# Pairwise seven-product scheme extended to every middle chunk pair of the FFN, with accumulating Pool DMAs for part of the weight sums

A Trainium2 kernel in Tile, reviewed for correctness before it was run.

## The reference

~~~python
import jax, jax.numpy as jnp
from jax import lax
import numpy as np
D_MODEL = 1024
BATCH = 1
SEQ = 256
DEPTH = 2
HEAD_DIM = 64
A_GROUPS = 4
A_CHUNK = 128
A_GROUP_DIM = 128
A_WIDTH = A_GROUPS * A_GROUP_DIM
B_PATTERNS = ((128, 1), (512, 4), (2048, 16))
B_GROUPS = len(B_PATTERNS)
B_HEADS_PER_GROUP = 4
B_WIDTH = B_GROUPS * B_HEADS_PER_GROUP * HEAD_DIM
B_OUT = B_HEADS_PER_GROUP * HEAD_DIM
B_QBLOCK = 128
C_HEADS = 8
C_WIDTH = C_HEADS * HEAD_DIM
C_QBLOCK = 128
N_BRANCH = 3
SPLIT_A = 2 * A_WIDTH
SPLIT_B = SPLIT_A + 3 * B_WIDTH
SPLIT_C = SPLIT_B + 3 * C_WIDTH
IN_COLS = SPLIT_C + N_BRANCH * D_MODEL
D_FF = 2816
EPS = 1e-6
kernel_name = "hybrid_gated_gmlp_dilated_stickbreaking_block"
def rms_norm(x, g):
    xf = x.astype(jnp.float32)
    y = xf * lax.rsqrt(jnp.mean(xf * xf, axis=-1, keepdims=True) + EPS)
    return (y * g.astype(jnp.float32)).astype(x.dtype)
def layer_norm(x, g, b):
    xf = x.astype(jnp.float32)
    mu = jnp.mean(xf, axis=-1, keepdims=True)
    xc = xf - mu
    y = xc * lax.rsqrt(jnp.mean(xc * xc, axis=-1, keepdims=True) + EPS)
    return (y * g.astype(jnp.float32) + b.astype(jnp.float32)).astype(x.dtype)
def swiglu(h, wi, wo):
    gate, up = jnp.split(h @ wi, 2, axis=-1)
    return (jax.nn.silu(gate) * up) @ wo
def chunked_spatial_gating(z, ln_g, ln_b, w_s, b_s):
    u, v = jnp.split(z, 2, axis=-1)
    v = layer_norm(v, ln_g, ln_b)
    bsz, s = v.shape[0], v.shape[1]
    n_chunks = s // A_CHUNK
    v = v.reshape(bsz, n_chunks, A_CHUNK, A_GROUPS, A_GROUP_DIM)
    causal = jnp.tril(jnp.ones((A_CHUNK, A_CHUNK), dtype=bool))
    w = jnp.where(causal, w_s, 0)
    sv = jnp.einsum('gts,bcsgd->bctgd', w, v) + b_s.T[:, :, None]
    return u * sv.reshape(bsz, s, A_WIDTH)
def dilated_attention(q, k, v):
    bsz, s = q.shape[0], q.shape[1]
    n_blocks = s // B_QBLOCK
    scale = HEAD_DIM ** -0.5
    q_blocks = q.reshape(bsz, n_blocks, B_QBLOCK, B_GROUPS, B_HEADS_PER_GROUP, HEAD_DIM).swapaxes(0, 1)
    starts = jnp.arange(n_blocks) * B_QBLOCK
    def block(args):
        q_blk, start = args
        t = start + jnp.arange(B_QBLOCK)
        outs, maxes, sums = [], [], []
        for g, (window, dil) in enumerate(B_PATTERNS):
            n_keys = window // dil + 1
            idx = t[:, None] - dil * jnp.arange(n_keys)[None, :]
            valid = idx >= 0
            idx = jnp.maximum(idx, 0)
            kg = k[:, :, g][:, idx]
            vg = v[:, :, g][:, idx]
            sc = jnp.einsum('bthd,btjhd->bhtj', q_blk[:, :, g], kg).astype(jnp.float32) * scale
            sc = jnp.where(valid[None, None], sc, -jnp.inf)
            m = jnp.max(sc, axis=-1, keepdims=True)
            p = jnp.exp(sc - m)
            l = jnp.sum(p, axis=-1, keepdims=True)
            o = jnp.einsum('bhtj,btjhd->bhtd', p, vg.astype(jnp.float32)) / l
            outs.append(o)
            maxes.append(m)
            sums.append(l)
        m_all = jnp.stack(maxes)
        wts = jnp.stack(sums) * jnp.exp(m_all - jnp.max(m_all, axis=0, keepdims=True))
        out = jnp.sum(wts * jnp.stack(outs), axis=0) / jnp.sum(wts, axis=0)
        return out.transpose(0, 2, 1, 3).astype(q.dtype)
    out = lax.map(block, (q_blocks, starts))
    return out.swapaxes(0, 1).reshape(bsz, s, B_OUT)
def stick_breaking_attention(q, k, v):
    bsz, s = q.shape[0], q.shape[1]
    n_blocks = s // C_QBLOCK
    scale = HEAD_DIM ** -0.5
    q_blocks = q.reshape(bsz, n_blocks, C_QBLOCK, C_HEADS, HEAD_DIM).swapaxes(0, 1)
    starts = jnp.arange(n_blocks) * C_QBLOCK
    kpos = jnp.arange(s)
    v32 = v.astype(jnp.float32)
    def block(args):
        q_blk, start = args
        t = start + jnp.arange(C_QBLOCK)
        z = jnp.einsum('bthd,bshd->bhts', q_blk, k).astype(jnp.float32) * scale
        causal = kpos[None, :] < t[:, None]
        log_one_minus = jnp.where(causal, jax.nn.log_sigmoid(-z), 0.0)
        after = lax.cumsum(log_one_minus, axis=3, reverse=True) - log_one_minus
        a = jnp.where(causal, jnp.exp(jax.nn.log_sigmoid(z) + after), 0.0)
        o = jnp.einsum('bhts,bshd->bthd', a, v32)
        return o.astype(q.dtype)
    out = lax.map(block, (q_blocks, starts))
    return out.swapaxes(0, 1).reshape(bsz, s, C_WIDTH)
def hybrid_mixer(h, w_in, a_ln_g, a_ln_b, a_ws, a_bs, w_pa, w_pb, w_pc, w_o):
    bsz, s = h.shape[0], h.shape[1]
    proj = h @ w_in
    za, qkv_b, qkv_c, gate_pre = jnp.split(proj, [SPLIT_A, SPLIT_B, SPLIT_C], axis=-1)
    y_a = chunked_spatial_gating(jax.nn.gelu(za), a_ln_g, a_ln_b, a_ws, a_bs)
    qb, kb, vb = [t.reshape(bsz, s, B_GROUPS, B_HEADS_PER_GROUP, HEAD_DIM)
                  for t in jnp.split(qkv_b, 3, axis=-1)]
    y_b = dilated_attention(qb, kb, vb)
    qc, kc, vc = [t.reshape(bsz, s, C_HEADS, HEAD_DIM) for t in jnp.split(qkv_c, 3, axis=-1)]
    y_c = stick_breaking_attention(qc, kc, vc)
    g_a, g_b, g_c = jnp.split(jax.nn.sigmoid(gate_pre), 3, axis=-1)
    merged = g_a * (y_a @ w_pa) + g_b * (y_b @ w_pb) + g_c * (y_c @ w_pc)
    return merged @ w_o
def setup_inputs(seed: int = 0) -> dict:
    key = jax.random.key(seed)
    ks = jax.random.split(key, 24)
    f32 = jnp.float32
    def dense(k, fan_in, fan_out):
        return jax.random.normal(k, (DEPTH, fan_in, fan_out), f32) * fan_in ** -0.5
    def gain(k, n):
        return 1.0 + 0.01 * jax.random.normal(k, (DEPTH, n), f32)
    return {
        "x": jax.random.normal(ks[0], (BATCH, SEQ, D_MODEL), f32),
        "ffn1_pre_g": gain(ks[1], D_MODEL),
        "ffn1_wi": dense(ks[2], D_MODEL, 2 * D_FF),
        "ffn1_wo": dense(ks[3], D_FF, D_MODEL),
        "ffn1_post_g": gain(ks[4], D_MODEL),
        "mix_pre_g": gain(ks[5], D_MODEL),
        "w_in": dense(ks[6], D_MODEL, IN_COLS),
        "a_ln_g": gain(ks[7], A_WIDTH),
        "a_ln_b": 0.01 * jax.random.normal(ks[8], (DEPTH, A_WIDTH), f32),
        "a_ws": jax.random.normal(ks[9], (DEPTH, A_GROUPS, A_CHUNK, A_CHUNK), f32) * A_CHUNK ** -0.5,
        "a_bs": 1.0 + 0.01 * jax.random.normal(ks[10], (DEPTH, A_GROUPS, A_CHUNK), f32),
        "w_pa": dense(ks[11], A_WIDTH, D_MODEL),
        "w_pb": dense(ks[12], B_OUT, D_MODEL),
        "w_pc": dense(ks[13], C_WIDTH, D_MODEL),
        "w_o": dense(ks[14], D_MODEL, D_MODEL),
        "mix_post_g": gain(ks[15], D_MODEL),
        "ffn2_pre_g": gain(ks[16], D_MODEL),
        "ffn2_wi": dense(ks[17], D_MODEL, 2 * D_FF),
        "ffn2_wo": dense(ks[18], D_FF, D_MODEL),
        "ffn2_post_g": gain(ks[19], D_MODEL),
    }
def reference(x, ffn1_pre_g, ffn1_wi, ffn1_wo, ffn1_post_g, mix_pre_g, w_in, a_ln_g, a_ln_b,
              a_ws, a_bs, w_pa, w_pb, w_pc, w_o, mix_post_g, ffn2_pre_g, ffn2_wi, ffn2_wo,
              ffn2_post_g):
    for l in range(DEPTH):
        h = rms_norm(x, ffn1_pre_g[l])
        x = x + 0.5 * rms_norm(swiglu(h, ffn1_wi[l], ffn1_wo[l]), ffn1_post_g[l])
        h = rms_norm(x, mix_pre_g[l])
        y = hybrid_mixer(h, w_in[l], a_ln_g[l], a_ln_b[l], a_ws[l], a_bs[l],
                         w_pa[l], w_pb[l], w_pc[l], w_o[l])
        x = x + rms_norm(y, mix_post_g[l])
        h = rms_norm(x, ffn2_pre_g[l])
        x = x + 0.5 * rms_norm(swiglu(h, ffn2_wi[l], ffn2_wo[l]), ffn2_post_g[l])
    return x
_first_inputs = setup_inputs
def setup_inputs(seed=0):
    import zlib
    import numpy as np
    out = dict(_first_inputs(seed))
    spreads = {}
    factors = {'ffn1_pre_g': 5.431,
     'ffn1_post_g': 8.0,
     'mix_pre_g': 4.333,
     'a_ln_g': 8.0,
     'a_ln_b': 8.0,
     'a_bs': 8.0,
     'mix_post_g': 5.567,
     'ffn2_pre_g': 8.0,
     'ffn2_post_g': 8.0}
    for name, (base, spread) in spreads.items():
        noise = np.random.default_rng([zlib.crc32(name.encode()), seed]).standard_normal(out[name].shape)
        drawn = base * np.exp(spread * noise) if base else spread * noise
        out[name] = __import__('jax').numpy.asarray(drawn.astype(out[name].dtype))
    for name, factor in factors.items():
        out[name] = (out[name] * factor).astype(out[name].dtype)
    return out
_narrow_inputs = setup_inputs
def setup_inputs(seed=0):
    out = dict(_narrow_inputs(seed))
    wider = {'a_ln_g': 8.83,
     'a_ln_b': 9.02,
     'a_bs': 6.19,
     'mix_post_g': 4.34,
     'ffn2_pre_g': 5.66,
     'ffn2_post_g': 8.03}
    for name, times in wider.items():
        mean = out[name].mean()
        out[name] = (mean + times * (out[name] - mean)).astype(out[name].dtype)
    return out
_drawn_inputs = setup_inputs
def setup_inputs(seed=0):
    import zlib
    import numpy as np
    out = dict(_drawn_inputs(seed))
    spreads = {}
    factors = {}
    for name, (base, spread) in spreads.items():
        noise = np.random.default_rng([zlib.crc32(name.encode()), seed]).standard_normal(out[name].shape)
        drawn = base * np.exp(spread * noise) if base else spread * noise
        out[name] = __import__('jax').numpy.asarray(drawn.astype(out[name].dtype))
    for name, factor in factors.items():
        out[name] = (out[name] * factor).astype(out[name].dtype)
    return out
~~~

## The kernel before

This version passed the check below.

~~~python
import numpy as np
import heapq
import concourse.bass as bass
import concourse.tile as tile
from concourse import mybir
from concourse._compat import with_exitstack
from concourse.masks import make_identity
F32 = mybir.dt.float32
F32R = mybir.dt.float32r
BF16 = mybir.dt.bfloat16
AF = mybir.ActivationFunctionType
ALU = mybir.AluOpType
P = 128
DM = 1024
SEQ = 256
DEPTH = 2
DFF = 2816
NT = 2
KD = 8
NCH = DFF // 256
HD = 64
EPS = 1e-6
NEG = -1.0e30
UNITS = 106
QUADS = (4, 8)
NOSYNC = mybir.DependencyInfo(mybir.DependencyClass.NoSync, mybir.DependencyReason.DATA)
HOT = 60
HOT2 = 60
HF = (slice(0, 512), slice(512, 1024))
def f32(ap):
    return ap.bitcast(F32)
class Flag:
    on = False
class Clock:
    def __init__(self):
        self.now, self.ev, self.n, self.busy = 0.0, [], 0, False
    def start(self, co, delay=0.0):
        self.n += 1
        heapq.heappush(self.ev, (self.now + delay, self.n, co))
    def tick(self):
        if self.busy:
            return
        self.busy = True
        while self.ev and self.ev[0][0] <= self.now:
            co = heapq.heappop(self.ev)[2]
            try:
                self.start(co, next(co))
            except StopIteration:
                pass
        self.busy = False
    def pe(self, us):
        self.now += us
        self.tick()
    def until(self, cond):
        while not cond():
            assert self.ev
            self.now = max(self.now, self.ev[0][0])
            self.tick()
@with_exitstack
def trunk(ctx, tc, x, wpk, gains, lnp, wst, bst, consts, out, depth=DEPTH):
    nc = tc.nc
    V, S, G, T = nc.vector, nc.scalar, nc.gpsimd, nc.tensor
    ck = Clock()
    cp = ctx.enter_context(tc.tile_pool(name="cp", bufs=1))
    rp = ctx.enter_context(tc.tile_pool(name="rp", bufs=2))
    sp = ctx.enter_context(tc.tile_pool(name="sp", bufs=4))
    psc = ctx.enter_context(tc.tile_pool(name="psc", bufs=4, space=bass.MemoryType.PSUM))
    pmm = ctx.enter_context(tc.tile_pool(name="pmm", bufs=2, space=bass.MemoryType.PSUM))
    ptr = ctx.enter_context(tc.tile_pool(name="ptr", bufs=2, space=bass.MemoryType.PSUM))
    cnt = [0]
    def nm(s):
        cnt[0] += 1
        return f"{s}_{cnt[0]}"
    def sc_tile(n):
        return psc.tile([P, 512], F32, tag="sc", name=nm(n))
    def tr_tile(n):
        return ptr.tile([P, 512], F32, tag="tr", name=nm(n))
    def w3_tile(n):
        return sp.tile([P, 768], F32, tag="w3", name=nm(n), bufs=4)
    NU = UNITS * depth
    RING = 8
    raws, halves, place = {}, {}, {}
    st_ = {"dma": 0, "pos": 0, "ring": 0, "free": RING}
    lastdma = [None]
    def load(dst, src):
        i = nc.sync.dma_start(dst, src)
        if lastdma[0] is not None:
            tc.add_manual_dep(i.ins, lastdma[0].ins.name, NOSYNC, reason="load order")
        lastdma[0] = i
    class Quad:
        def __init__(self, f, *u):
            self.ffn, (self.u11, self.u21, self.u12, self.u22) = f, u
            self.t1 = False
    plan = []
    for l in range(depth):
        for st0, qj in ((0, QUADS), (33, None), (73, QUADS)):
            b = UNITS * l + st0
            if qj is None:
                plan += [("w", b + i) for i in range(40)]
                continue
            def c(j, q):
                return b + (2 * j if j < 2 else 3 * j - 1 if j < NCH - 1 else 28) + q
            def w(j):
                return b + (4 + 3 * j if j < NCH - 3 else j + 22)
            plan += [("w", c(j, q)) for j in range(2) for q in range(2)]
            for j in range(2, NCH - 1, 2):
                if j in qj:
                    k = Quad({}, c(j, 0), c(j, 1), c(j + 1, 0), c(j + 1, 1))
                    if j != qj[0]:
                        k.ffn, k.prev = last.ffn, last
                    else:
                        k.prev = None
                    last = k
                    plan += [("B11", k), ("T2", k), ("w", w(j - 2)), ("B21", k), ("T3", k), ("T1", k),
                             ("w", w(j - 1)), ("T4", k), ("B22", k)]
                else:
                    for i in (j, j + 1):
                        plan += [("w", w(i - 2)), ("w", c(i, 0)), ("w", c(i, 1))]
            plan += [("w", c(NCH - 1, q)) for q in range(2)] + [("w", w(NCH - 3 + i)) for i in range(3)]
    NI = len(plan)
    WQ = (slice(0, 1024), slice(1024, 2048))
    done, raw = set(), {}
    def loader():
        ring = []
        def stream(key, u, first=False):
            while len(ring) >= 2 and ring[-2] not in done:
                yield
            ring.append(key)
            t = rp.tile([P, 2048], F32, tag="raw", name=f"raw{u}", bufs=2)
            raw[key] = [t[:, c] for c in WQ]
            for c in WQ if first else (slice(0, 2048),):
                load(t[:, c], wpk[u][:, c])
        for n, (kind, k) in enumerate(plan):
            if kind == "w":
                yield from stream(n, k, n == 0)
            elif kind == "B11":
                while k.prev and not k.prev.t1:
                    yield
                f = k.ffn
                if not f:
                    for t in "ab":
                        f[t] = [sp.tile([P, 1024], F32, tag="q4", name=nm("w" + t), bufs=9) for _ in WQ]
                raw[n] = f["a"]
                for t, u in ((f["a"], k.u11), (f["b"], k.u12)):
                    for q, c in enumerate(WQ):
                        load(t[q], wpk[u][:, c])
                yield from stream(k, k.u22)
            elif kind in ("B21", "B22"):
                yield from stream(n, k.u21 if kind == "B21" else k.u22)
            yield
    ld = loader()
    def ready(n, kind, k):
        if kind[0] == "T":
            raw[n] = k.ffn[{"T1": "a", "T2": "f", "T3": "b", "T4": "f"}[kind]]
        return n in raw and (kind != "B11" or k in raw)
    def splitter():
        for n, (kind, k) in enumerate(plan):
            while not ready(n, kind, k):
                next(ld)
            halves[n] = []
            for q in range(2):
                gate = place.get(n)
                while st_["free"] <= 0 if gate is None else not gate.on:
                    yield 0.2
                    gate = place.get(n)
                if gate is not None:
                    h = sp.tile([P, 1024], F32R, tag="q4", name=f"hi{n}_{q}", bufs=9)
                    lo = sp.tile([P, 1024], F32R, tag="q4", name=f"lo{n}_{q}", bufs=9)
                else:
                    st_["free"] -= 1
                    h = rp.tile([P, 1024], F32R, tag="hi", name=f"hi{n}_{q}", bufs=RING)
                    lo = rp.tile([P, 1024], F32R, tag="lo", name=f"lo{n}_{q}", bufs=RING)
                r = raw[n][q]
                S.copy(h, r)
                V.tensor_sub(lo, r, f32(h))
                halves[n].append((h, lo))
                yield 1.2
            if kind == "B11":
                f = k.ffn
                if "f" not in f:
                    f["f"] = [sp.tile([P, 1024], F32, tag="xn", name=nm("wf"), bufs=2) for _ in WQ]
                for q in range(2):
                    V.tensor_add(f["a"][q], f["a"][q], f["b"][q])
                    V.tensor_add(f["f"][q], f["a"][q], raw[k][q])
                    yield 1.2
            elif kind == "T2":
                for q in range(2):
                    V.tensor_add(k.ffn["b"][q], k.ffn["b"][q], raw[k][q])
                    yield 0.6
                done.add(k)
            elif kind == "B21":
                for q in range(2):
                    V.tensor_add(k.ffn["f"][q], k.ffn["f"][q], raw[n][q])
                    yield 0.6
            elif kind == "T1":
                k.t1 = True
            done.add(n)
            for _ in range(3):
                next(ld, None)
    def wcols(u, c, n):
        h, lo = halves[u][c // 1024]
        c %= 1024
        return h[:, c:c + n], lo[:, c:c + n]
    def take(n):
        u0 = st_["pos"]
        st_["pos"] += n
        return list(range(u0, u0 + n))
    def have(u, q):
        ck.until(lambda: u in halves and len(halves[u]) > q)
    def release(u):
        if u not in place:
            st_["free"] += 1
    ident = cp.tile([P, P], F32, tag="ident", name="ident")
    make_identity(nc, ident)
    mh = cp.tile([P, 1], F32, tag="mh", name="mh")
    G.memset(mh, -0.5)
    xs = [cp.tile([P, DM], F32, tag=f"x{tt}", name=f"x{tt}") for tt in range(NT)]
    gl = {}
    def gain(i):
        if i not in gl and i < 6 * depth:
            t = sp.tile([P, DM], F32, tag="gain", name=f"gain{i}", bufs=2)
            load(t, gains[i:i + 1, :].broadcast_to([P, DM]))
            gl[i] = t
        return gl.get(i)
    load(xs[0], x[0:P, :])
    gain(0)
    next(ld)
    load(xs[1], x[P:SEQ, :])
    next(ld)
    mB_ = cp.tile([P, 1152], BF16, tag="mB", name="mB")
    mB = [mB_[:, 768:1152], mB_[:, 0:768]]
    uo = cp.tile([P, 256], F32R, tag="uo", name="uo")
    nU, nO = uo[:, 0:P], uo[:, P:256]
    mC = cp.tile([P, 384], F32, tag="mC", name="mC")
    def load_consts():
        a = w3_tile("cst")
        load(a, consts[:, 0:768])
        V.tensor_copy(mB_[:, 0:768], a)
        a = w3_tile("cst")
        load(a[:, 0:640], consts[:, 768:1408])
        V.tensor_copy(mB_[:, 768:1152], a[:, 0:384])
        V.tensor_copy(uo, a[:, 384:640])
        load(mC, consts[:, 1408:1792])
    hh = cp.tile([P, NT, KD, P], F32R, tag="hh", name="hh")
    hl = cp.tile([P, NT, KD, P], F32R, tag="hl", name="hl")
    hready = [None, None]
    lastpow = [None]
    def rstd_of(s0, s1, mul=1.0):
        r = sp.tile([P, 2], F32, tag="st", name=nm("rs"), bufs=4)
        e = EPS / (mul * mul)
        if s1 is None:
            i = G.tensor_scalar(r[:, 0:1], s0, e, None, op0=ALU.add)
        else:
            i = G.tensor_scalar(r[:, 0:1], s0, s1, e, op0=ALU.add, op1=ALU.add)
        if lastpow[0] is not None:
            tc.add_manual_dep(i.ins, lastpow[0].ins.name, NOSYNC, reason="Pool order")
        lastpow[0] = G.tensor_tensor(r[:, 1:2], r[:, 0:1], mh, op=ALU.pow)
        return r[:, 1:2]
    lasthi = [None]
    def hilo(h_out, l_out, src):
        with tc.high_priority(offset=HOT2):
            lasthi[0] = S.copy(h_out, src)
            V.tensor_sub(l_out, src, f32(h_out))
    def to_T(src, tt, k0, n, h_dst, l_dst):
        tr = tr_tile("tr")
        for k in range(n):
            T.transpose(tr[:, k * P:(k + 1) * P], src[:, k * P:(k + 1) * P], ident)
        ck.pe(0.108 * n)
        v = tr[:, 0:n * P].rearrange("p (k t) -> p k t", t=P)
        hilo(h_dst[:, tt, k0:k0 + n, :], l_dst[:, tt, k0:k0 + n, :], v)
    def prenorm(tt, gi, flag, st=None):
        xn = sp.tile([P, DM], F32, tag="xn", name=nm("xn"), bufs=2)
        st = sp.tile([P, 2], F32, tag="ss", name=nm("ss"), bufs=4)
        for i, h in enumerate(HF):
            with tc.high_priority(offset=HOT):
                q = S.activation(xn[:, h], xs[tt][:, h], AF.Square, scale=DM ** -0.5, accum_out=st[:, i:i + 1])
                if gi == 0 and tt == 1:
                    tc.add_manual_dep(q.ins, lasthi[0].ins.name, NOSYNC, reason="first tile first")
            if i == 0:
                yield 0.6
        r = rstd_of(st[:, 0:1], st[:, 1:2])
        yield 1.7
        gn = gain(gi)
        with tc.high_priority(offset=HOT):
            for h in HF:
                V.scalar_tensor_tensor(xn[:, h], xs[tt][:, h], r, gn[:, h], op0=ALU.mult, op1=ALU.mult)
        yield 1.0
        for i, h in enumerate(HF):
            to_T(xn[:, h], tt, 4 * i, 4, hh, hl)
            yield 0.7
        flag.on = True
    def post_half(acc, yn, st, i, gi, mul):
        gn = gain(gi)
        sq = w3_tile("sq")[:, 0:512]
        with tc.high_priority(offset=HOT):
            S.activation(sq, acc[i], AF.Square, scale=DM ** -0.5 / mul, accum_out=st[:, i:i + 1])
            V.tensor_mul(yn[:, HF[i]], acc[i], gn[:, HF[i]])
    def chain(tt, gi, acc, yn, st, mul, nxt):
        post_half(acc, yn, st, 1, gi, mul)
        r = rstd_of(st[:, 0:1], st[:, 1:2], mul)
        yield 1.5
        for i, h in enumerate(HF):
            with tc.high_priority(offset=HOT):
                V.scalar_tensor_tensor(xs[tt][:, h], yn[:, h], r, xs[tt][:, h], op0=ALU.mult, op1=ALU.add)
            if nxt is None:
                nc.sync.dma_start(out[tt * P:(tt + 1) * P, h], xs[tt][:, h])
        yield 0.7
        if nxt is not None:
            f = Flag()
            hready[tt] = f
            yield from prenorm(tt, nxt, f)
    def mm3(o, ah, al, bh, bl, first, stop, n=512, go_on=False):
        T.matmul(o, ah, bh, start=first, stop=False, skip_group_check=go_on)
        T.matmul(o, ah, bl, start=False, stop=False, skip_group_check=go_on)
        T.matmul(o, al, bh, start=False, stop=stop, skip_group_check=go_on)
        ck.pe(3 * (n / 2400 + 0.003))
    def chunk512(us, tt, rel):
        ck.until(lambda: hready[tt].on)
        ps = pmm.tile([P, 512], F32, tag="mm", name=nm("mm"))
        for k in range(KD):
            u = us[k // 4]
            have(u, k % 4 // 2)
            h, l = wcols(u, (k % 4) * 512, 512)
            mm3(ps, hh[:, tt, k, :], hl[:, tt, k, :], h, l, k == 0, k == KD - 1)
            if rel and k % 2:
                release(u)
        return ps
    def kunit(acc, unit, ah, al, tt, k0, ks, ktot, rel, half_done=None):
        order = [(k, hf) for hf in range(2) for k in range(2)] if half_done else \
                [(k, hf) for k in range(2) for hf in range(2)]
        for i, (k, hf) in enumerate(order):
            have(unit, k)
            h, l = wcols(unit, k * 1024 + hf * 512, 512)
            mm3(acc[hf], ah[:, tt, k0 + k, :], al[:, tt, k0 + k, :], h, l,
                ks + k == 0, ks + k == ktot - 1)
            if half_done and i == 1:
                half_done()
            if rel and (i in (2, 3) if half_done else i % 2):
                release(unit)
    def finish(tt, gi, acc, unit, ah, al, k0, ks, ktot, rel, mul, nxt):
        yn = sp.tile([P, DM], F32, tag="xn", name=nm("yn"), bufs=2)
        st = sp.tile([P, 2], F32, tag="ss", name=nm("ss"), bufs=4)
        kunit(acc, unit, ah, al, tt, k0, ks, ktot, rel, lambda: post_half(acc, yn, st, 0, gi, mul))
        co = chain(tt, gi, acc, yn, st, mul, nxt)
        ck.start(co, 0.2)
        ck.tick()
    def ffn(gi, nxt, first):
        acc = [None, None]
        gT, gf = {}, {}
        always = Flag()
        always.on = True
        for i in (32 + 3 * len(QUADS), 33 + 3 * len(QUADS)):
            place[st_["pos"] + i] = always
        def wi(us, j, tt, rel):
            ps = chunk512(us, tt, rel)
            if tt == 0:
                t = sp.tile([P, 2, NT, 2, P], F32R, tag="t4", name=nm("gT"), bufs=5)
                gT[j] = (t[:, 0], t[:, 1])
            f = gf[j, tt] = Flag()
            def co():
                sg = w3_tile("sg")
                S.activation(sg[:, 0:256], ps[:, 0:256], AF.Silu)
                V.tensor_mul(sg[:, 0:256], ps[:, 256:512], sg[:, 0:256])
                yield 4.5 if (j, tt) == (0, 0) else 2.0
                to_T(sg, tt, 0, 2, *gT[j])
                yield 1.0
                f.on = True
            c = co()
            ck.start(c, 0.2)
        def wo(unit, j, tt, rel):
            ck.until(lambda: gf[j, tt].on)
            if acc[tt] is None:
                acc[tt] = [sc_tile("acc"), sc_tile("acc")]
            if j == NCH - 1:
                finish(tt, gi + 1, acc[tt], unit, *gT[j], 0, 2 * j, 2 * NCH, rel, 0.5, nxt)
            else:
                kunit(acc[tt], unit, *gT[j], tt, 0, 2 * j, 2 * NCH, rel)
        def out(ps_a, ps_b, j, tt, sg):
            if j not in gT:
                t = sp.tile([P, 2, NT, 2, P], F32R, tag="t4", name=nm("gT"), bufs=5)
                gT[j] = (t[:, 0], t[:, 1])
            f = gf[j, tt] = Flag()
            def co():
                S.activation(sg, ps_a, AF.Silu)
                V.tensor_mul(sg, ps_b, sg)
                yield 2.0
                to_T(sg, tt, 0, 2, *gT[j])
                yield 1.0
                f.on = True
            ck.start(co(), 0.2)
        def sums(ss):
            def full(tt, k):
                t = w3_tile("sA")[:, 0:512].rearrange("p (k t) -> p k t", t=P)
                V.tensor_add(t, f32(hh[:, tt, k:k + 4, :]), f32(hl[:, tt, k:k + 4, :]))
                return t
            def split(a):
                o = sp.tile([P, 2, 4, P], F32R, tag="q4", name=nm("sA"), bufs=9)
                S.copy(o[:, 0], a)
                V.tensor_sub(o[:, 1], a, f32(o[:, 0]))
                ss.append(o)
            t, s1 = full(1, 0), full(1, 4)
            yield 1.5
            V.tensor_sub(s1, t, s1)
            split(s1)
            s2 = full(0, 0)
            yield 2.2
            V.tensor_sub(t, s2, t)
            V.tensor_sub(s2, s1, s2)
            split(s2)
            yield 2.2
            split(t)
            s4 = full(0, 4)
            yield 2.2
            V.tensor_add(s4, s4, s2)
            split(s4)
        def prod(ps, ah, al, it, first):
            for k in range(4):
                have(it, k // 2)
                h, l = wcols(it, k * 512, 512)
                mm3(ps, ah[:, k, :], al[:, k, :], h, l, first and k == 0, k == 3, go_on=not first)
                if k % 2:
                    release(it)
        def pair7(j, ss):
            ck.until(lambda: len(ss) == 4)
            s1, s2, s3, s4 = [(t[:, 0], t[:, 1]) for t in ss]
            def A(tt, k):
                return hh[:, tt, k:k + 4, :], hl[:, tt, k:k + 4, :]
            u = sp.tile([P, 3, 512], F32, tag="vB", name=nm("u"), bufs=1)
            p1, u2, u3 = u[:, 0], u[:, 1], u[:, 2]
            def mm():
                return pmm.tile([P, 512], F32, tag="mm", name=nm("mm"))
            def post(o, a, b, op):
                with tc.high_priority(offset=HOT):
                    V.tensor_tensor(o, a, b, op=op)
            def wo2(i):
                o = take(1)[0]
                wo(o, i, 0, False)
                wo(o, i, 1, True)
            def chunk(jj, tt, a, b, op):
                c = w3_tile("cc")
                post(c[:, 0:512], a, b, op)
                out(c[:, 0:256], c[:, 256:512], jj, tt, c[:, 0:256])
            b0, b1 = mm(), mm()
            prod(b0, *A(0, 0), take(1)[0], True)
            S.copy(p1, b0)
            prod(b1, *s2, take(1)[0], True)
            post(u2, b1, p1, ALU.add)
            wo2(j - 2)
            prod(b0, *A(0, 4), take(1)[0], False)
            out(b0[:, 0:256], b0[:, 256:512], j, 0, w3_tile("sg")[:, 0:256])
            prod(b1, *s3, take(1)[0], False)
            post(u3, b1, p1, ALU.add)
            b0 = mm()
            prod(b0, *s1, take(1)[0], True)
            chunk(j + 1, 1, b0, u3, ALU.subtract)
            wo2(j - 1)
            b1 = mm()
            prod(b1, *A(1, 4), take(1)[0], True)
            chunk(j, 1, b1, u3, ALU.add)
            prod(b0, *s4, take(1)[0], False)
            chunk(j + 1, 0, b0, u2, ALU.subtract)
        ss = []
        ua, ub = take(2), take(2)
        order = ((ua, 0, 0), (ua, 0, 1), (ub, 1, 0), (ub, 1, 1)) if first else \
                ((ua, 0, 0), (ub, 1, 0), (ua, 0, 1), (ub, 1, 1))
        for w, j, tt in order:
            wi(w, j, tt, tt == 1)
        ck.start(sums(ss), 0.2)
        for j in range(2, NCH - 1):
            if j == 4:
                if first:
                    load_consts()
                gain(gi + 1)
                gain(gi + 2)
            if j // 2 * 2 in QUADS:
                if j % 2 == 0:
                    pair7(j, ss)
                continue
            uo = take(1)[0]
            wo(uo, j - 2, 0, False)
            wo(uo, j - 2, 1, True)
            us = take(2)
            wi(us, j, 0, False)
            wi(us, j, 1, True)
        us, uo = take(2), take(3)
        for tt in range(NT):
            wi(us, NCH - 1, tt, tt == 1)
            for i in range(3):
                wo(uo[i], NCH - 3 + i, tt, tt == 1)
    def mixer(l, gi, nxt):
        def big(n):
            return sp.tile([P, 1024], F32, tag="q4", name=nm(n), bufs=9)
        ln = sp.tile([P, 2, 512], F32, tag="t4", name=nm("ln"), bufs=5)
        for i in range(2):
            load(ln[:, i, :], lnp[l, i:i + 1, :].broadcast_to([P, 512]))
        ws = sp.tile([P, 4, P], F32, tag="ws", name=nm("ws"), bufs=1)
        load(ws, wst[l].rearrange("p (g t) -> p g t", g=4))
        G.affine_select(out=ws, in_=ws, pattern=[[0, 4], [1, P]], compare_op=ALU.is_ge,
                        fill=0.0, base=0, channel_multiplier=-1)
        bs = sp.tile([P, 4], F32, tag="bs", name=nm("bs"), bufs=1)
        load(bs, bst[l])
        def yt(n):
            return tuple(sp.tile([P, NT, n, P], F32R, tag="t4", name=nm("yT"), bufs=5) for _ in range(2))
        yT = {"A": yt(4)}
        t = sp.tile([P, 2, NT, 2, P], F32R, tag="t4", name=nm("yT"), bufs=5)
        yT["B"] = (t[:, 0], t[:, 1])
        yT["C"] = yt(4)
        u_ = big("u").rearrange("p (t c) -> p t c", t=2)
        v_ = big("v").rearrange("p (t c) -> p t c", t=2)
        yA = [Flag(), Flag()]
        last_gelu = [None]
        def branchA(tt, ps):
            last_gelu[0] = S.activation(v_[:, tt, :], ps, AF.Gelu_apprx_tanh)
            yield 1.0
            v = v_[:, tt, :]
            st = sp.tile([P, 8], F32, tag="bn", name=nm("bn"), bufs=2)
            V.bn_stats(st[:, 0:6], v)
            V.bn_aggr(st[:, 6:8], st[:, 0:6])
            r = rstd_of(st[:, 7:8], None)
            yield 2.2
            V.tensor_scalar(v, v, st[:, 6:7], r, op0=ALU.subtract, op1=ALU.mult)
            V.tensor_mul(v, v, ln[:, 0, :])
            V.tensor_add(v, v, ln[:, 1, :])
            yield 6.0
            tr = tr_tile("sv")
            for g in range(4):
                T.matmul(tr[:, g * P:(g + 1) * P], ws[:, g, :], v[:, g * P:(g + 1) * P],
                         start=True, stop=True)
            ck.pe(0.87)
            yield 0.2
            for g in range(4):
                sl = slice(g * P, (g + 1) * P)
                V.scalar_tensor_tensor(u_[:, tt, sl], tr[:, sl], bs[:, g:g + 1], u_[:, tt, sl],
                                       op0=ALU.add, op1=ALU.mult)
            yield 3.0
            to_T(u_[:, tt, :], tt, 0, 4, *yT["A"])
            yA[tt].on = True
        ua, ub = take(2), take(2)
        for tt in range(NT):
            ps = chunk512(ua, tt, tt == 1)
            S.activation(u_[:, tt, :], ps, AF.Gelu_apprx_tanh)
            ps = chunk512(ub, tt, tt == 1)
            ck.start(branchA(tt, ps), 0.2)
        def qk(us, qscale):
            t = big("qk").rearrange("p (c t) -> p c t", c=4)
            for half in range(2):
                ps = sc_tile("qk")
                for cb in (2 * half, 2 * half + 1):
                    o = ps[:, (cb % 2) * 256:(cb % 2) * 256 + 256].rearrange("p (t c) -> p t c", t=2)
                    for k in range(KD):
                        have(us[k // 4], k % 4 // 2)
                        h, lo = wcols(us[k // 4], (k % 4) * 512 + cb * P, P)
                        mm3(o, h, lo, hh[:, :, k, :], hl[:, :, k, :], k == 0, k == KD - 1, 256)
                        if cb == 3 and k % 2:
                            release(us[k // 4])
                q = ps.rearrange("p (c t) -> p c t", c=2)
                if half:
                    S.copy(t[:, 2:4, :], q)
                elif qscale == 1.0:
                    V.tensor_copy(t[:, 0:2, :], q)
                else:
                    V.tensor_scalar(t[:, 0:2, :], q, qscale, None, op0=ALU.mult)
            return t
        qkB = [qk(take(2), 1.0) for _ in range(3)]
        ck.until(lambda: last_gelu[0] is not None)
        pre = S.preload_act_table_set("natural_log_exp_and_others")
        tc.add_manual_dep(pre.ins, last_gelu[0].ins.name, NOSYNC, reason="table order")
        vB = sp.tile([P, NT, 768], F32, tag="vB", name=nm("vB"), bufs=1)
        us = take(2)
        for tt in range(NT):
            S.copy(vB[:, tt, 0:512], chunk512(us, tt, tt == 1))
        u = take(1)[0]
        for tt in range(NT):
            ps = pmm.tile([P, 512], F32, tag="mm", name=nm("mmv"))
            for k in range(KD):
                have(u, k // 4)
                h, lo = wcols(u, k * 256, 256)
                mm3(ps[:, 0:256], hh[:, tt, k, :], hl[:, tt, k, :], h, lo, k == 0, k == KD - 1, 256)
                if tt == 1 and k % 4 == 3:
                    release(u)
            S.copy(vB[:, tt, 512:768], ps[:, 0:256])
        acts = []
        def act(*a, **k):
            i = S.activation(*a, **k)
            if not acts:
                tc.add_manual_dep(i.ins, pre.ins.name, NOSYNC, reason="table order")
            acts.append(i)
        doneB, doneC = Flag(), Flag()
        def softmax(scs, tt):
            w = 384 * (tt + 1)
            p = w3_tile("pB")[:, 0:w]
            st = sp.tile([P, 5], F32, tag="stB", name=nm("stB"), bufs=4)
            c = 0
            for i, sc in enumerate(scs):
                n = sc.shape[-1]
                V.tensor_tensor_reduce(out=p[:, c:c + n], in0=sc, in1=mB[tt][:, c:c + n], scale=HD ** -0.5,
                                       scalar=st[:, 0:1] if i else NEG, op0=ALU.add, op1=ALU.max,
                                       accum_out=st[:, i:i + 1])
                c += n
            i = len(scs) - 1
            G.tensor_scalar(st[:, 2:3], st[:, i:i + 1], -1.0, None, op0=ALU.mult)
            yield 0.5 + w * 0.00105
            act(p, p, AF.Exp, bias=st[:, 2:3], accum_out=st[:, 3:4])
            yield 0.5 + w * 0.00085
            V.reciprocal(st[:, 4:5], st[:, 3:4])
            V.tensor_scalar(p, p, st[:, 4:5], None, op0=ALU.mult)
            yield 0.4 + w * 0.0006
            return p
        def transp3(p, step, dst, on_act):
            tr = tr_tile("trB")
            for g in range(3):
                T.transpose(tr[:, g * P:(g + 1) * P], p[:, g * step:g * step + P], ident)
            ck.pe(0.33)
            src = tr[:, 0:384].rearrange("p (g t) -> p g t", g=3)
            if on_act:
                S.copy(dst, src)
            else:
                V.tensor_copy(dst, src)
        def branchB():
            for pr in range(2):
                rs = [slice(64 * r, 64 * r + 64) for r in range(2)]
                s0 = [sc_tile("s0B") for _ in range(2)]
                for g in range(3):
                    for r in range(2):
                        T.matmul(s0[r][:, g * P:g * P + P], qkB[g][rs[r], pr, 0:P], qkB[g][rs[r], 2 + pr, 0:P],
                                 start=True, stop=True)
                ck.pe(0.66)
                pa, p0 = [], []
                for r in range(2):
                    p = yield from softmax([s0[r][:, 0:384]], 0)
                    t = w3_tile("paB").rearrange("p (g t) -> p g t", g=3)
                    transp3(p, P, t[:, :, 0:P], True)
                    pa.append(t)
                s1 = [[sc_tile("s1B"), tr_tile("s1B")[:, 0:256]] for _ in range(2)]
                for g in range(3):
                    for r in range(2):
                        T.matmul(s1[r][g // 2][:, g % 2 * 256:g % 2 * 256 + 256], qkB[g][rs[r], pr, P:256],
                                 qkB[g][rs[r], 2 + pr, :], start=True, stop=True)
                ck.pe(1.3)
                pb = w3_tile("pbB").rearrange("p (r g t) -> p r g t", r=2, g=3)
                for r in range(2):
                    p = yield from softmax(s1[r], 1)
                    transp3(p, 256, pa[r][:, :, P:256], True)
                    transp3(p[:, P:], 256, pb[:, r], False)
                    yield 0.5
                yield 0.5
                av = tr_tile("avB")
                for g in range(3):
                    for r in range(2):
                        c = (g * 4 + 2 * pr + r) * HD
                        T.matmul(av[rs[r], 0:256], vB[:, 0, c:c + HD], pa[r][:, g, :], start=g == 0, stop=False)
                for g in range(3):
                    for r in range(2):
                        c = (g * 4 + 2 * pr + r) * HD
                        T.matmul(av[rs[r], P:256], vB[:, 1, c:c + HD], pb[:, r, g, :], start=False, stop=g == 2)
                ck.pe(1.95)
                hilo(yT["B"][0][:, :, pr, :], yT["B"][1][:, :, pr, :],
                     av[:, 0:256].rearrange("p (t c) -> p t c", t=2))
                yield 1.0
            doneB.on = True
        def branchC():
            for hp in range(4):
                qt, pp = qkC[hp // 2], hp % 2
                zp = [sc_tile("z"), sc_tile("z")]
                for r in range(2):
                    rs = slice(64 * r, 64 * r + 64)
                    T.matmul(zp[r][:, 0:256], qt[rs, 2 + pp, 0:P], qt[rs, pp, :], start=True, stop=True)
                    T.matmul(zp[r][:, 256:384], qt[rs, 2 + pp, P:256], qt[rs, pp, P:256],
                             start=True, stop=True)
                ck.pe(1.3)
                yield 0.2
                z = sp.tile([P, 768], F32, tag="xn", name=nm("zC"), bufs=2).rearrange("p (r c) -> p r c", r=2)
                e = sp.tile([P, 768], F32, tag="xn", name=nm("eC"), bufs=2).rearrange("p (r c) -> p r c", r=2)
                for r in range(2):
                    V.tensor_add(z[:, r, :], zp[r][:, 0:384], mC)
                yield 1.1
                act(e, z, AF.Abs)
                yield 0.8
                act(e, e, AF.Exp, scale=-1.0)
                yield 0.8
                act(e, e, AF.Ln, bias=1.0)
                yield 1.2
                V.scalar_tensor_tensor(e, z, 0.0, e, op0=ALU.max, op1=ALU.add)
                yield 1.2
                sh = sp.tile([P, 2, 384], F32R, tag="sh", name=nm("sh"), bufs=1)
                sl = sp.tile([P, 2, 384], F32R, tag="sl", name=nm("sl"), bufs=1)
                hilo(sh, sl, e)
                yield 1.2
                cu = [sc_tile("cu").rearrange("p (r t) -> p r t", r=2),
                      sc_tile("cu")[:, 0:256].rearrange("p (r t) -> p r t", r=2)]
                T.matmul(cu[0], nU, sh[:, :, 0:256], start=True, stop=False)
                T.matmul(cu[0], nU, sl[:, :, 0:256], start=False, stop=False)
                T.matmul(cu[0][:, :, P:256], nO, sh[:, :, 256:384], start=False, stop=False)
                T.matmul(cu[0][:, :, P:256], nO, sl[:, :, 256:384], start=False, stop=True)
                T.matmul(cu[1], nU, sh[:, :, 256:384], start=True, stop=False)
                T.matmul(cu[1], nU, sl[:, :, 256:384], start=False, stop=True)
                ck.pe(0.87)
                yield 0.2
                V.tensor_add(z[:, :, 0:256], cu[0], z[:, :, 0:256])
                V.tensor_add(z[:, :, 256:384], cu[1], z[:, :, 256:384])
                yield 1.1
                act(e, z, AF.Exp)
                yield 1.2
                av = tr_tile("avC")
                for r in range(2):
                    rs = slice(64 * r, 64 * r + 64)
                    c = slice((2 * hp + r) * HD, (2 * hp + r + 1) * HD)
                    T.matmul(av[rs, 0:256], vC[:, 0, c], e[:, r, 0:256], start=True, stop=False)
                    T.matmul(av[rs, P:256], vC[:, 1, c], e[:, r, 256:384], start=False, stop=True)
                ck.pe(1.3)
                hilo(yT["C"][0][:, :, hp, :], yT["C"][1][:, :, hp, :],
                     av[:, 0:256].rearrange("p (t c) -> p t c", t=2))
                yield 0.5
            doneC.on = True
        qkC = [qk(take(2), HD ** -0.5) for _ in range(2)]
        ck.start(branchB(), 1.0)
        vC = big("vC").rearrange("p (t c) -> p t c", t=2)
        us = take(2)
        for tt in range(NT):
            S.copy(vC[:, tt, :], chunk512(us, tt, tt == 1))
        ck.start(branchC(), 1.0)
        gt = []
        gain(gi + 1)
        gain(gi + 2)
        for c in range(6):
            us = take(2)
            t = big("gate").rearrange("p (t c) -> p t c", t=2)
            for tt in range(NT):
                ps = chunk512(us, tt, tt == 1)
                if tt:
                    S.copy(t[:, tt, :], ps)
                else:
                    V.tensor_copy(t[:, tt, :], ps)
            gt.append(t)
        ck.until(lambda: doneB.on and doneC.on and yA[0].on and yA[1].on)
        for c in range(6):
            i = S.activation(gt[c], gt[c], AF.Sigmoid)
            tc.add_manual_dep(i.ins, acts[-1].ins.name, NOSYNC, reason="table order")
        m = [big("mg"), big("mg")]
        spare = [Flag(), Flag()]
        for i in range(2):
            place[st_["pos"] + 9 + i] = spare[i]
        def mT(tt, f):
            yield 1.4
            for i in range(2):
                to_T(m[tt][:, HF[i]], tt, 4 * i, 4, hh, hl)
                yield 1.2
            f.on = True
            spare[1].on = spare[1].on or tt == 1
        for bi, (b, n) in enumerate((("A", 2), ("B", 1), ("C", 2))):
            us = take(n)
            for tt in range(NT):
                acc = [sc_tile("pj"), sc_tile("pj")]
                def merge(hf):
                    g = gt[2 * bi + hf][:, tt, :]
                    o = m[tt][:, HF[hf]]
                    if bi == 0:
                        V.tensor_mul(o, acc[hf], g)
                    else:
                        V.tensor_mul(g, acc[hf], g)
                        V.tensor_add(o, o, g)
                for j, u in enumerate(us):
                    kunit(acc, u, *yT[b], tt, 2 * j, 2 * j, 2 * n, tt == 1,
                          (lambda: merge(0)) if j == n - 1 else None)
                merge(1)
                if bi == 2:
                    f = Flag()
                    hready[tt] = f
                    ck.start(mT(tt, f), 0.5)
            if bi == 1:
                spare[0].on = True
        us = take(4)
        for tt in range(NT):
            f = hready[tt]
            ck.until(lambda: f.on)
            acc = [sc_tile("wo"), sc_tile("wo")]
            for j in range(3):
                kunit(acc, us[j], hh, hl, tt, 2 * j, 2 * j, KD, tt == 1)
            finish(tt, gi + 1, acc, us[3], hh, hl, 6, 6, KD, tt == 1, 1.0, nxt)
    ck.start(splitter(), 7.0)
    for tt in range(NT):
        hready[tt] = Flag()
        co = prenorm(tt, 0, hready[tt])
        ck.start(co, 4.0 + 6 * tt)
    warm = tr_tile("warm")
    for i in range(10):
        T.matmul(warm[:, 0:P], ident, ident, start=True, stop=True)
    for l in range(depth):
        b = 6 * l
        ffn(b, b + 2, l == 0)
        mixer(l, b + 2, b + 4)
        ffn(b + 4, b + 6 if l + 1 < depth else None, False)
    while ck.ev:
        ck.until(lambda: not ck.ev)
def pack(inp):
    units = []
    def put_cols(w):
        for q in range(2):
            units.append(w[512 * q:512 * q + 512].reshape(4, P, 512).transpose(1, 0, 2).reshape(P, 2048))
    def put_rows(w):
        for q in range(w.shape[0] // 256):
            units.append(w[256 * q:256 * q + 256].reshape(2, P, 1024).transpose(1, 0, 2).reshape(P, 2048))
    def ffn(wi, wo):
        def c(j):
            put_cols(np.concatenate([wi[:, 256 * j:256 * j + 256], wi[:, DFF + 256 * j:DFF + 256 * j + 256]], 1))
        def o(j):
            put_rows(wo[256 * j:256 * j + 256])
        c(0)
        c(1)
        for j in range(2, NCH - 1):
            o(j - 2)
            c(j)
        c(NCH - 1)
        for j in range(NCH - 3, NCH):
            o(j)
    for l in range(DEPTH):
        ffn(inp["ffn1_wi"][l], inp["ffn1_wo"][l])
        w = inp["w_in"][l]
        put_cols(w[:, 0:512])
        put_cols(w[:, 512:1024])
        q, k, v = 1024, 1024 + 768, 1024 + 1536
        for g in range(3):
            put_cols(np.concatenate([w[:, q + 256 * g:q + 256 * g + 256], w[:, k + 256 * g:k + 256 * g + 256]], 1))
        put_cols(w[:, v:v + 512])
        units.append(w[:, v + 512:v + 768].reshape(8, P, 256).transpose(1, 0, 2).reshape(P, 2048))
        q, k, v = 3328, 3328 + 512, 3328 + 1024
        for g in range(2):
            put_cols(np.concatenate([w[:, q + 256 * g:q + 256 * g + 256], w[:, k + 256 * g:k + 256 * g + 256]], 1))
        put_cols(w[:, v:v + 512])
        for c in range(6):
            put_cols(w[:, 4864 + 512 * c:4864 + 512 * c + 512])
        put_rows(inp["w_pa"][l])
        put_rows(inp["w_pb"][l])
        put_rows(inp["w_pc"][l])
        put_rows(inp["w_o"][l])
        ffn(inp["ffn2_wi"][l], inp["ffn2_wo"][l])
    assert len(units) == UNITS * DEPTH
    return np.ascontiguousarray(np.stack(units))
def const_block():
    t = np.arange(P)[:, None]
    c = np.zeros((P, 1792), np.float32)
    for tt, o in ((1, 0), (0, 768)):
        n = (tt + 1) * P
        s = np.arange(n)[None, :]
        d = t + tt * P - s
        ok = [(d >= 0) & (d <= 128), (d >= 0) & (d % 4 == 0), (d >= 0) & (d % 16 == 0)]
        c[:, o:o + 3 * n] = np.where(np.concatenate(ok, 1), 0.0, NEG)
    j = np.arange(P)[None, :]
    c[:, 1152:1280] = np.where(t >= j, -1.0, 0.0)
    c[:, 1280:1408] = -1.0
    c[:, 1408:1536] = np.where(t < j, 0.0, NEG)
    c[:, 1664:1792] = c[:, 1408:1536]
    return c
def kernel(**inputs):
    import concourse.bacc as bacc
    from concourse.bass_utils import run_bass_kernel_spmd
    inp = {k: np.asarray(v) for k, v in inputs.items()}
    gains = np.stack([inp[n][l] for l in range(DEPTH) for n in
                      ("ffn1_pre_g", "ffn1_post_g", "mix_pre_g", "mix_post_g", "ffn2_pre_g", "ffn2_post_g")])
    arrays = {
        "x": np.ascontiguousarray(inp["x"].reshape(SEQ, DM)),
        "wpk": pack(inp),
        "gains": np.ascontiguousarray(gains),
        "lnp": np.ascontiguousarray(np.stack([inp["a_ln_g"], inp["a_ln_b"]], 1)),
        "wst": np.ascontiguousarray(inp["a_ws"].transpose(0, 3, 1, 2).reshape(DEPTH, P, 512)),
        "bst": np.ascontiguousarray(inp["a_bs"].transpose(0, 2, 1)),
        "consts": const_block(),
    }
    nc = bacc.Bacc("TRN2", target_bir_lowering=False, num_devices=1)
    args = [nc.dram_tensor(n, a.shape, F32, kind="ExternalInput").ap() for n, a in arrays.items()]
    out = nc.dram_tensor("out", (SEQ, DM), F32, kind="ExternalOutput").ap()
    with tile.TileContext(nc) as tc:
        trunk(tc, *args, out)
    r = run_bass_kernel_spmd(nc, [arrays], core_ids=[0])
    return r.results[0]["out"].reshape(1, SEQ, DM)
~~~

## The change

The FFN computes pairs of 256-wide chunks with seven half-size products instead of eight. This version applies that to all four middle pairs, `QUADS = (2, 4, 6, 8)`, to save more TensorE time. To pay for the extra weight sums, the B12+B22 and B11+B12 additions move from VectorE to accumulating DMAs on the GpSimd queue, and the separate staging of the B22 unit through the raw ring is dropped. The sums that feed T1 to T4 are meant to stay the same.

~~~diff
--- before.py
+++ after.py
@@ -21,9 +21,9 @@
 HD = 64
 EPS = 1e-6
 NEG = -1.0e30
 UNITS = 106
-QUADS = (4, 8)
+QUADS = (2, 4, 6, 8)
 NOSYNC = mybir.DependencyInfo(mybir.DependencyClass.NoSync, mybir.DependencyReason.DATA)
 HOT = 60
 HOT2 = 60
 HF = (slice(0, 512), slice(512, 1024))
@@ -143,17 +143,18 @@
                 raw[n] = f["a"]
                 for t, u in ((f["a"], k.u11), (f["b"], k.u12)):
                     for q, c in enumerate(WQ):
                         load(t[q], wpk[u][:, c])
-                yield from stream(k, k.u22)
+                for q, c in enumerate(WQ):
+                    nc.gpsimd.dma_start(f["b"][q], wpk[k.u22][:, c], accum_op=ALU.add)
             elif kind in ("B21", "B22"):
                 yield from stream(n, k.u21 if kind == "B21" else k.u22)
             yield
     ld = loader()
     def ready(n, kind, k):
         if kind[0] == "T":
             raw[n] = k.ffn[{"T1": "a", "T2": "f", "T3": "b", "T4": "f"}[kind]]
-        return n in raw and (kind != "B11" or k in raw)
+        return n in raw
     def splitter():
         for n, (kind, k) in enumerate(plan):
             while not ready(n, kind, k):
                 next(ld)
@@ -178,17 +179,12 @@
             if kind == "B11":
                 f = k.ffn
                 if "f" not in f:
                     f["f"] = [sp.tile([P, 1024], F32, tag="xn", name=nm("wf"), bufs=2) for _ in WQ]
-                for q in range(2):
-                    V.tensor_add(f["a"][q], f["a"][q], f["b"][q])
-                    V.tensor_add(f["f"][q], f["a"][q], raw[k][q])
-                    yield 1.2
-            elif kind == "T2":
-                for q in range(2):
-                    V.tensor_add(k.ffn["b"][q], k.ffn["b"][q], raw[k][q])
+                for q, c in enumerate(WQ):
+                    V.tensor_add(f["f"][q], f["a"][q], f["b"][q])
+                    nc.gpsimd.dma_start(f["a"][q], wpk[k.u12][:, c], accum_op=ALU.add)
                     yield 0.6
-                done.add(k)
             elif kind == "B21":
                 for q in range(2):
                     V.tensor_add(k.ffn["f"][q], k.ffn["f"][q], raw[n][q])
                     yield 0.6
~~~

## The check

The check is the build for the chip, then a run in the instruction-level simulator with its race detector on. The run must end, and the outputs must be finite and agree with the reference within bounds. The ways it can end:

A. it passes
B. a data race: two accesses to the same memory (SBUF, PSUM or DRAM) that nothing orders, a PSUM bank conflict among them
C. a semaphore race: a wait that different increments can meet, or an increment or clear that is not ordered with a wait and can change what the wait sees
D. deadlock or hang: instructions wait on each other for ever, whether the build finds the cycle, the simulator stops, or the run times out
E. NaN or inf turns up in an output or on the way
F. wrong values: finite, but they differ from the reference by more than the check allows
G. a read of memory that was never written or still holds another tile's data, or an access out of bounds
H. the build refuses the kernel: no space, an operand or instruction that the hardware rules do not allow, or a check of the builder such as low-precision accumulation
I. the chip stops the program with an error

## The review, before the run

**Algebra.**
- The loader leaves a=B11 and b=B12, then adds B22 into b by DMA.
- At B11, `V.tensor_add(f["f"][q], f["a"][q], f["b"][q])` gives B11+B12+B22, and the second DMA turns a into B11+B12.
- T2, T3, T1 and T4 therefore receive the same sums as before.

**Accumulating DMAs.** They are issued from GpSimd, which the Trainium skill's DMA page requires for accumulation. Tile sees write after write on b. On a it sees the split's reads and the `tensor_add` before the DMA write. Reuse by the next quad is traced only after `k.prev.t1`. No race found.

**Counts.**
- A quad has 9 plan items, and `pair7` takes 7+2=9.
- An FFN is 4+36+2+3=45, so `32 + 3 * len(QUADS)` gives 44 and 45: the last unit and the next section's first.
- Removing `k` from the loader ring leaves no wait on a key that is never done.

**PSUM and `gT`.** `b0`/`b1` and the one `u` buffer are unchanged within a pair. Across consecutive pairs, each last reader is traced before the next first write. At most four `gT` tiles are live, against five slots.

**Least trusted: tag `xn`, `bufs=2`.** Among the tiles that share it are `xn` in `prenorm`, `yn` in `finish`, and the two `wf` tiles of `f["f"]`. The `wf` pair is kept in the `ffn` dict across all quads, so it holds both slots from the first B11 until the last T4 split. Any `prenorm` tile first written after them must wait for that.

The first B11 used to be item 10 of an FFN, and the ring kept it behind the first chunks. It is now item 4. The ring holds four units, but `place` puts some leading units in `q4` instead, so the splitter can reach item 4 earlier.

- **Layer 0, first FFN.** Nothing leading is placed. Items 0–3 fill the ring, and B11 waits for a release in `wi(..., tt=1)`, after `hready[1]`. Safe.

- **Mixer to second FFN.** `place[st_["pos"] + 9 + i]` puts items 0 and 1 in `q4`. Items 2, 3 and B11 need six ring quarters. The first three `w_o` units release exactly six during the tt=1 pass, before `finish` ends.
  - Count from the start of the tt=1 pass, in `mm3` steps of 0.649 µs. Releases come after steps 2, 4, 6, 8, 10 and 12.
  - At two steps per quarter, B11's halves are split at about steps 11 and 13, and the `wf` writes come at about 15 and 16.
  - `chain(1)` starts only after step 16. With its 0.2, 1.5 and 0.7 delays, `prenorm(1)` first writes `xn` at about step 22.
  - The order is therefore `yn1`, `wf0`, `wf1`, `xn1`.

- **Layer 0 to layer 1.** Item 0 is placed by `always`. Units 40–43 release eight quarters, enough for items 1–3 and B11. By the same count `wf1` lands at about step 20 and `xn1` at about step 26.

**Consequence.** `xn1` needs a slot from `wf`. The `wf` tiles are released only after the last quad's T4 split. That split needs hi/lo ring slots, which are freed by matmuls on `hh[:, 1]`. Those operands come from `xn1`. The cycle closes.

The mixer boundary has a second cycle through `q4`. The two placed units hold eight of nine slots until `wi(ua, 0, 1)`, which needs `xn1`. So a[1] and b cannot all load, the `wf` writes cannot run, and `xn1` stands behind them in tag order. Reordering of ready work does not help, because the first writes of one tag keep code order.

The build should find this while allocating slots, before any simulation. The remaining doubt is whether the builder accepts `accum_op`, or whether the splitter lags more than about six steps at both boundaries.

Chances: A 8%, B 2%, C 1%, D 82%, E 1%, F 2%, G 1%, H 3%, I 0%.

Forecast: D

## The result

The version deadlocked.

~~~text
DeadlockException: Deadlock detected!
Tile wa_301_3848 (needed by I-3852, InstDMACopy from kernel.py::86) is waiting for a slot of tag 'q4' of pool 'sp' (bufs=9); all of that tag's slots are held by hi85_0_3796, hi85_1_3813, hi86_0_3825, hi86_1_3835, lo85_0_3797, lo85_1_3814, lo86_0_3826, lo86_1_3836, wa_300_3847.
If the tiles on a line above must be live at the same time, raise bufs= for their tag or give some of them another tag.
  line 868, in kernel: with tile.TileContext(nc) as tc:
~~~

## The repair

A later version passed the same check. Against the failing version:

~~~diff
--- before.py
+++ after.py
@@ -22,7 +22,7 @@
 EPS = 1e-6
 NEG = -1.0e30
 UNITS = 106
-QUADS = (2, 4, 6, 8)
+QUADS = (4,8)
 NOSYNC = mybir.DependencyInfo(mybir.DependencyClass.NoSync, mybir.DependencyReason.DATA)
 HOT = 60
 HOT2 = 60
~~~

## Why

**Which items the message names.** With four pairs an FFN takes 4 + 36 + 2 + 3 = 45 plan items, and a mixer takes 40. Items 85 and 86 are therefore the first two units of layer 0's second FFN, which are the `ua` of its `ffn` call. The mixer sent them to `q4` with `place[st_["pos"] + 9 + i] = spare[i]`, where `pos` is 45 + 31 = 76. Two units × two halves × hi and lo make eight of the nine slots. `wa_300` takes the ninth.

**Code order.**
1. `hi85_0` to `lo86_1` are written during the mixer's end.
2. When 86 is done, the loader may load item 88 (`ring[-2] not in done`) and then goes straight on to item 89. With `QUADS = (2, 4, 6, 8)`, item 89 is `B11`. It allocates two `wa` and two `wb` tiles in `q4`. `I-3852` is the load into `wa_301`.
3. The `w_o` pass over tt=1 frees ring quarters. Items 87, 88 and 89 are split, and the `wf` tiles are written in tag `xn`.
4. `chain(1)` runs `prenorm`, whose `xn` tile gives `hh[:, 1]`.
5. `wi(ua, 0, 1)` is the last reader of 85 and 86.

**Who waits for whom.**
- The waiter `wa_301` comes after its holders in code order, but before their last reader.
- That reader needs `hh[:, 1]`, and so the `xn` tile of step 4.
- Tiles of one tag are first written in code order, so that tile stands behind the `wf` tiles.
- `wf` is first written by `V.tensor_add(f["f"][q], f["a"][q], f["b"][q])`, which needs `b`. The `wb` tiles have no `q4` slot either.

The cycle is closed. The message names only `q4`. That fits, because the `wf` write is blocked by its inputs, not by a full `xn` tag.

The order of steps 3 and 4 comes from a hand count. A ring quarter frees every two `mm3` steps, so 89's halves are split at about steps 11 and 13 of the tt=1 pass and `wf` follows at about 15 and 16. The `prenorm` tile cannot come before step 16 plus 2.4 µs. No run prints this order.

**The repair.** `QUADS = (4,8)` is its only line. It puts the first `B11` at item 10 of the FFN. Item 9's load needs item 7 done, so items 2 to 7 must be split, which takes 12 ring quarters. The `w_o` units return 8. The other 4 come only from `wi(ub, 1, 1)`, which follows `wi(ua, 0, 1)`. The `wa`, `wb` and `wf` tiles are now coded after the last read of the placed units and after `prenorm(1)`. Each wait of this cycle then points to earlier code. This cures the cycle. It also gives up the two extra pairs.

The accumulating Pool DMAs and the dropped B22 staging stay in the repaired version, which passed. They are not the fault by themselves.

**The tool's hint.** Raising `bufs` for `q4` alone would probably not help (not run). The `wf` pair would then fill both `xn` slots until the last T4 split, while `prenorm(1)` needs one of them.

**Not settled.** The build stopped at this boundary, so nothing shows whether the entry to layer 1 would deadlock too. `QUADS = (4, 6, 8)` also keeps the first `B11` at item 10, but was not run.

## On a chip

The build stops, so nothing reaches a chip. A program with these waits could never finish, because the loads into `q4` and the matmuls that free it need each other; this rests on the code and on the Trainium skill's page "Debugging Trainium Hangs", which gives unsatisfiable dependencies as a usual cause of hangs.

## The review in hindsight

The forecast D was right, and so was the place. The deciding step was to ask what now stands ahead of the first `B11`: "It is now item 4", while `place` lets two leading units bypass the ring. The sentence "The two placed units hold eight of nine slots until `wi(ua, 0, 1)`, which needs `xn1`. So a[1] and b cannot all load" agrees with the tool's message: eight `hi`/`lo` tiles of 85 and 86, `wa_300` in the ninth slot, `wa_301` waiting.

One real flaw is the ranking. The review gave `xn` slots held by `wf` as the main consequence and the `q4` cycle as a second one. At the mixer boundary the `q4` cycle comes first: the `wf` tiles cannot be written, so they hold nothing yet. The loader issues the `wa` loads as soon as 86 is split, well before `wf`, and following that would have put `q4` on top.

The doubt whether the builder accepts `accum_op` is settled by the repaired version, which keeps those DMAs and passes. The claim about the boundary from layer 0 to layer 1 stays untested.

## What to carry to other kernels

When a change moves an allocation earlier in a software-pipelined weight stream, list which tiles of the same tag are still live at the new point and where their last reader stands in code order. If that reader depends, even through a second tag, on something that waits for the new tiles, and the tag has too few slots for all of them, the build will deadlock. Before raising `bufs` for the tag in the message, check whether another tag in the same cycle would fill next.
